# A change to a kernel

A Trainium2 kernel in raw Bass. Each change is traced through the code before it is run; then its result is given, and at the end why.

## The inputs

From the reference program:

~~~python
D_MODEL = 2048
BATCH = 1
SEQ = 256
DEPTH = 1
DEC_BATCH = 8
DEC_SEQ = 1
PAST_LEN = 2048
PAGE_SIZE = 128
D_CONV = D_MODEL // 2
CONV_W = 3
N_HEADS = 8
DK = D_MODEL // 32
DV = 2 * DK
QK_W = N_HEADS * 2 * DK
V_W = N_HEADS * DV
ROT_DIM = DK // 4
ROPE_THETA = 500000.0
N_MEM = 256
MEM_HEADS = 4
MEM_HD = D_MODEL // 8
CROSS_W = MEM_HEADS * MEM_HD
N_BRANCH = 3
N_KEYS = 128
N_EXPERTS = N_KEYS * N_KEYS
PEER_HEADS = 8
PEER_TOPK = 16
D_KEY = 256
Q_BLOCK = 128
PEER_BLOCK = 128
EPS = 1e-6
NEG_INF = -1e30
IN_WIDTHS = (D_CONV, D_CONV, D_CONV, QK_W, QK_W, V_W, CROSS_W, N_BRANCH * D_MODEL)
IN_COLS = sum(IN_WIDTHS)
SPLIT_POINTS = tuple(int(s) for s in np.cumsum(IN_WIDTHS)[:-1])
kernel_name = "hybrid_conv_diffattn_mem_peer_step"
~~~

The reference program's inputs, by name, type and shape:

~~~text
x_prompt: float32 [1, 256, 2048]
x_sample: float32 [8, 1, 2048]
mem_prompt: float32 [1, 256, 2048]
cache_k: float32 [1, 160, 128, 8, 128]
cache_v: float32 [1, 160, 128, 8, 128]
page_table: int32 [8, 16]
state_conv: float32 [1, 8, 2, 1024]
cache_mem_k: float32 [1, 8, 256, 4, 256]
cache_mem_v: float32 [1, 8, 256, 4, 256]
norm1_w: float32 [1, 2048]
w_in: float32 [1, 2048, 13312]
conv_w: float32 [1, 3, 1024]
q_norm_w: float32 [1, 64]
k_norm_w: float32 [1, 64]
lambda_q1: float32 [1, 64]
lambda_k1: float32 [1, 64]
lambda_q2: float32 [1, 64]
lambda_k2: float32 [1, 64]
subln_w: float32 [1, 128]
mem_norm_w: float32 [1, 2048]
w_mem_kv: float32 [1, 2048, 2048]
mq_norm_w: float32 [1, 256]
mk_norm_w: float32 [1, 256]
w_conv_out: float32 [1, 1024, 2048]
w_diff_out: float32 [1, 1024, 2048]
w_cross_out: float32 [1, 1024, 2048]
w_o: float32 [1, 2048, 2048]
norm2_w: float32 [1, 2048]
w_peer_q: float32 [1, 2048, 2048]
sub_keys: float32 [1, 2, 128, 128]
peer_u: float32 [1, 16384, 2048]
peer_v: float32 [1, 16384, 2048]
~~~

## The kernel

This version passes the check below. Parts that the changes do not touch are left out, as marked.

~~~python
from contextlib import ExitStack, contextmanager
import numpy as np
import concourse.bass as bass
from concourse import mybir
F32 = mybir.dt.float32
I32 = mybir.dt.int32
U32 = mybir.dt.uint32
ALU = mybir.AluOpType
ACT = mybir.ActivationFunctionType
X = mybir.AxisListType.X
ds = bass.ds
P = 128
D = 2048
KC = D // P
TP, TS = 256, 8
NT = TP + TS
DC = D // 2
BC = DC // P
HEADS, DK, DV = 8, 64, 128
# ... lines 20 to 22 left out
NKEY, PH, TOPK = 128, 8, 16
# ... lines 24 to 26 left out
BLK = 256
NR = 2
TILES = [(0, P), (P, P), (TP, TS)]
class Steps:
    def __init__(self, eng, sem):
        self.eng, self.sem, self.base, self.k = eng, sem, 0, 0
    def run(self, ins):
        ins.then_inc(self.sem, 1)
        self.k += 1
    def settle(self):
        self.eng.wait_ge(self.sem, self.base + self.k)
    def reach(self, k):
        self.eng.wait_ge(self.sem, self.base + k)
    def __call__(self, ins):
        self.run(ins)
        self.settle()
    @contextmanager
    def loop(self, n, per):
        base, k = self.base, self.k
        with self.eng.Fori(0, n) as i:
# ... lines 47 to 50 left out
def build(nc, A, O):
# ... lines 52 to 57 left out
    gate_col = [7 * 1024, 7 * 1024 + 2 * D, 7 * 1024 + D]
    cache_k = A["cache_k"][0].rearrange("n t h d -> (n t) (h d)")
    cache_v = A["cache_v"][0].rearrange("n t h d -> (n t) (h d)")
    cmem_k = A["cache_mem_k"][0].rearrange("b m h d -> (b m) (h d)")
    cmem_v = A["cache_mem_v"][0].rearrange("b m h d -> (b m) (h d)")
# ... lines 63 to 69 stand in the diff
            return ctx.enter_context(nc.sbuf_tensor("sb_" + name, shape, dt))
        def sem(name):
            return ctx.enter_context(nc.semaphore(name))
        ps = ctx.enter_context(nc.psum_tensor("ps", [P, 8, 512], F32))
        wring = sb("wring", [P, NR, KC, BLK])
# ... lines 75 to 91 left out
        cflat = conv[:, :, :].rearrange("p a b -> p (a b)")
        PART = 8
        temp = [ring4[:, :, :].rearrange("p a b -> p (a b)"), bregion[:, :]]
        x_rows, h2_rows = rows[:, :, 0:D], rows[:, :, D:2 * D]
# ... lines 96 to 101 left out
        scores = cflat[:, 0:3 * 2 * PH * NKEY].rearrange("p (t n) -> p t n", t=3)
# ... lines 103 to 117 left out
        idx_flat = rt[:, 1824:2208].bitcast(I32)
        gates = rt[:, 2208:2592].rearrange("p (t n) -> p t n", t=3)
        uidx = rt[:, 2824:2824 + 4 * TOPK].bitcast(I32).rearrange("p (s n) -> p s n", s=4)
        sidx, sgate = rt[:, 2624:2632].bitcast(I32), rt[:, 2632:2640]
        act_a, act_g, wexp = [rt[:, n:n + 4 * TOPK].rearrange("p (s n) -> p s n", s=4) for n in (1024, 1088, 1152)]
        own_a, own_g = rt[:, 1216:1224], rt[:, 1224:1232]
        own_shifted, own_idx_f = rt[:, 1232:1360], rt[:, 1360:1488]
        wz = rt[:, 2736:2800].rearrange("p (b c) -> p b c", b=TS)
        denom = rt[:, 2800:2824]
        diag = rt[:, 3072:3584].rearrange("p (s n) -> p s n", s=4)
        zero512 = rt[:, 3584:4096]
        score_rest = cs_rows[:, 0:2 * NKEY].rearrange("p (c n) -> p c n", c=2)
        cand, cand_rest, hot = [cs_rows[:, n:n + 256] for n in (256, 512, 768)]
        UR, ER = 4, 8
        w_slots = [wring[:, r].rearrange("p k n -> p (k n)")[:, h * D:(h + 1) * D] for r in range(NR) for h in range(2)]
# ... lines 133 to 139 stand in the diff
        PV = 2 + PAGES - DP
        weighed = work[:, 0:DC]
        own_heads = [sq_mkv[0:n, o:o + DC] for n, o in ((MH, 2 * DC), (HEADS, 3 * DC))]
        ident = sb("ident", [P, P])
# ... lines 144 to 158 left out
        tmpm = small[:, 0:3, :].rearrange("p a b -> p (a b)")[:, 0:NT]
        names = """consts x_in x_clear mem_in cols_in st_in small_in lam_in rope_in pt_in x_ss x_scaled xT_full xT_taken
            cols_full cols_ready st_full chunk_full chunk_taken tr_full rows_taken kprod_ready
            scores_clear q_ready qk_stored q_scratch kpage_used token_done conv_ready cs_full cs_rows
# ... lines 163 to 172 stand in the diff
        w_landed = [sem(f"w_landed{i}") for i in range(NR)]
        bw_landed = [sem(f"bw_landed{i}") for i in range(NR)]
        k_landed = [sem(f"k_landed{i}") for i in range(8)]
        v_landed = [sem(f"v_landed{i}") for i in range(VR + DR)]
# ... lines 177 to 193 stand in the diff
        def _(sp):
            sp.dma_start(colrows[0:16, :], A["norm1_w"][0].rearrange("(k p) -> k p", p=P)).then_inc(s["cols_in"], 16)
            sp.dma_start(colrows[16:32, :], A["mem_norm_w"][0].rearrange("(k p) -> k p", p=P)).then_inc(s["cols_in"], 16)
            sp.dma_start(colrows[32:56, :], A["conv_w"][0].rearrange("w (k p) -> (w k) p", p=P)).then_inc(s["cols_in"], 16)
            sp.dma_start(colrows[56:72, :], A["norm2_w"][0].rearrange("(k p) -> k p", p=P)).then_inc(s["cols_in"], 16)
            sp.dma_start(x_rows[:, 0:2, :], A["x_prompt"][0].rearrange("(t p) d -> p t d", p=P)).then_inc(s["x_in"], 16)
            sp.dma_start(x_rows[0:TS, 2, :], A["x_sample"].rearrange("b t d -> (b t) d")).then_inc(s["x_in"], 16)
            def fetch(r, src, col):
                sp.dma_start(wring[:, r], src[:, :, ds(col, BLK)]).then_inc(w_landed[r], 16)
            def stream(n, src, col, c0, before):
                for r in range(NR):
                    if before:
                        sp.wait_ge(s[before[0]], before[1] - 2 * (NR - 1 - r))
                    fetch(r, src, col + r * BLK)
                with sp.Fori(0, n // NR - 1) as i:
                    for r in range(NR):
                        sp.wait_ge(s["chunk_full"], i * (2 * NR) + (c0 + 2 * r + 2))
# ... lines 211 to 214 left out
            def gate_weights(b, n, r, i=0):
                sp.wait_ge(s["y_full"], i * (2 * NR) + (16 * b + 2 * n - 2))
                fetch(r, w_in, i * (NR * BLK) + (gate_col[b] + n * BLK))
            def branch_weights(b, n, r, i=0):
                sp.dma_start(bwring[:, r], w_br[b][:, :, ds(i * (NR * BLK) + n * BLK, BLK)]).then_inc(bw_landed[r], 16)
            for b in range(3):
                if b == 0:
                    for r in range(NR):
                        sp.wait_ge(s["chunk_full"], C_O - 2 * (NR - 1 - r))
                        fetch(r, w_in, gate_col[b] + r * BLK)
                    sp.wait_ge(s["chunk_full"], C_O)
# ... lines 226 to 232 left out
                    sp.wait_ge(s["attn_done"], 2)
# ... lines 234 to 238 left out
                else:
# ... lines 240 to 242 left out
                    with sp.Fori(0, 8 // NR - 1) as i:
                        for r in range(NR):
                            gate_weights(b, NR + r, r, i)
                            branch_weights(b, NR + r, r, i)
            stream(8, w_o, 0, C_O, ("y_full", 48))
            stream(8, w_pq, 0, C_PQ, ("chunk_full", C_PQ))
            sp.wait_ge(s["y_ready"], 1)
# ... lines 250 to 258 stand in the diff
            pool.sem_inc(s["kpage_used"], 8)
            pool.sem_inc(s["vpage_used"], VR)
# ... lines 261 to 267 stand in the diff
            pool.dma_start(st_rows, A["state_conv"][0].rearrange("b t c -> (b t) c")).then_inc(s["st_in"], 16)
            for dst, name in ((qn_w, "q_norm_w"), (kn_w, "k_norm_w"), (mq_w, "mq_norm_w"), (mk_w, "mk_norm_w")):
                pool.dma_start(dst[:, :], A[name][0:1, :].to_broadcast([P, dst.shape[1]])).then_inc(s["small_in"], 16)
            pool.dma_start(sub_w[:, :], A["subln_w"].rearrange("a p -> p a")).then_inc(s["small_in"], 16)
            for j, name in enumerate(("lambda_q1", "lambda_k1", "lambda_q2", "lambda_k2")):
                pool.dma_start(lam4[:, j, :], A[name][0:1, :].to_broadcast([P, DK])).then_inc(s["lam_in"], 16)
            pool.dma_start(h2_rows[:, 0:2, :], A["mem_prompt"][0].rearrange("(t p) d -> p t d", p=P)).then_inc(s["mem_in"], 16)
            pool.dma_start(rope[:, :, :], rope_tab).then_inc(s["rope_in"], 16)
            st(nc.gpsimd.memset(ident[:, :], 0.0))
            st(nc.gpsimd.affine_select(out=ident[:, :], in_=ident[:, :], compare_op=ALU.not_equal, fill=1.0, base=0,
# ... lines 278 to 286 left out
            def load_pages(i, g):
                par, half = g // 4 % 2, g % 2
                if g % 4 == 0:
                    b = i * 2 + g // 4
                    pool.wait_ge(s["token_done"], i * 2 + (g // 4 + 1))
                    pool.dma_start(qb[:, par, :], q_dram[ds(b, 1), :].to_broadcast([P, DC])).then_inc(qb_landed[par], 16)
# ... lines 293 to 316 left out
            with pool.Fori(0, TS // 2) as i:
                for par in range(2):
                    b = i * 2 + par
                    pool.wait_ge(s["token_done"], i * 2 + (TS + par + 1))
                    pool.dma_start(qb[:, par, :], mq_dram[ds(b, 1), :].to_broadcast([P, DC])).then_inc(qb_landed[par], 16)
# ... lines 322 to 331 left out
            pool.dma_start(O["conv_prompt"][0, 0], cs[0:2, :]).then_inc(s["conv_stored"], 16)
            pool.dma_start(O["conv_sample"][0, :, 1, :], cs[2:2 + TS, :]).then_inc(s["conv_stored"], 16)
            pool.dma_start(O["conv_sample"][0, :, 0, :], A["state_conv"][0, :, 1, :]).then_inc(s["conv_stored"], 16)
# ... lines 335 to 341 left out
            for c, name in ((0, "mem_k_prompt"), (1, "mem_v_prompt")):
                pool.dma_start(O[name][0, 0].rearrange("(t p) h d -> p t (h d)", p=P),
# ... lines 344 to 346 left out
            with pool.Fori(0, TS) as b:
# ... lines 348 to 363 left out
            pool.dma_start(x_rows[:, 0:2, :], A["x_prompt"][0].rearrange("(t p) d -> p t d", p=P)).then_inc(s["x_again"], 16)
            pool.dma_start(x_rows[0:TS, 2, :], A["x_sample"].rearrange("b t d -> (b t) d")).then_inc(s["x_again"], 16)
            st(nc.gpsimd.iota(iota_i, pattern=[[1, TOPK]], base=0, channel_multiplier=0))
            pool.sem_inc(s["consts"], 1)
            pool.wait_ge(s["mkv_stored"], 32)
            pool.wait_ge(s["conv_stored"], 48)
# ... lines 370 to 377 stand in the diff
            def gather_u(n, idx):
                pool.wait_ge(s["u_used"], n + 1)
                gather(peer_u, u_slots[n % UR], idx, u_landed[n % UR])
# ... lines 381 to 415 stand in the diff
            mm = nc.tensor.matmul
            pe.wait_ge(s["consts"], 1)
            pe.wait_ge(s["cols_in"], 64)
            nc.tensor.transpose(ps[:, 0, 0:72], colrows, ident[0:72, 0:72]).then_inc(s["cols_full"], 1)
            pe.wait_ge(s["st_in"], 16)
            for j in range(BC):
                last = nc.tensor.transpose(ps[:, 1, j * 16:(j + 1) * 16], ring4[0:16, 0, j * P:(j + 1) * P], ident[0:16, 0:16])
            last.then_inc(s["st_full"], 1)
            def transpose_rows(src, k, bank, tiles):
                for t, (first, n) in enumerate(tiles):
                    last = nc.tensor.transpose(ps[:, bank, first:first + n], src[0:n, t, k * P:(k + 1) * P], ident[0:n, 0:n])
                return last
            pe.wait_ge(s["x_scaled"], 1)
            for k in range(KC):
                if k >= 4:
                    pe.wait_ge(s["xT_taken"], k - 3)
                transpose_rows(x_rows, k, 4 + k % 4, TILES).then_inc(s["xT_full"], 1)
            pe.wait_ge(s["xT_taken"], KC)
            def chunk(r, c, n, rhs):
                pe.wait_ge(s["chunk_taken"], n + 1)
                for k in range(KC):
                    last = mm(ps[:, (2 * r + c) % 4, 0:NT], wring[:, r, k, c * P:(c + 1) * P], rhs[:, k, :], start=(k == 0), stop=(k == KC - 1))
                last.then_inc(s["chunk_full"], 1)
            def linear(g0, n_blocks, c0, rhs, turn=None):
                with pe.Fori(0, n_blocks // NR) as i:
                    for r in range(NR):
                        pe.wait_ge(w_landed[r], i * 16 + 16 * (g0 // NR + 1))
# ... lines 443 to 449 left out
            def turner(c0, m0):
                def turn(q, m):
                    pe.wait_ge(s["chunk_taken"], m + (c0 + 4 + 1))
                    pe.wait_ge(s["rows_taken"], m + (m0 + 1))
                    for t, (first, n) in enumerate(TILES):
                        last = nc.tensor.transpose(ps[0:n, 4 + q % 2, t * P:(t + 1) * P], zst[:, q % 2, first:first + n], ident[:, :])
                    last.then_inc(s["tr_full"], 1)
# ... lines 457 to 460 left out
            for k in range(KC):
                pe.wait_ge(s["xT_taken"], KC + k - 3)
                transpose_rows(h2_rows, k, 4 + k % 4, TILES[0:2]).then_inc(s["xT_full"], 1)
# ... lines 464 to 466 left out
            def conv_state():
                pe.wait_ge(s["conv_ready"], 1)
                pe.wait_ge(s["rows_taken"], 32 + 2)
                for j in range(BC):
                    last = nc.tensor.transpose(ps[0:2 + TS, 4 + j // 4, (j % 4) * P:(j % 4 + 1) * P], conv[:, BC + j, TP - 2:NT], ident[:, :])
                last.then_inc(s["cs_full"], 1)
            def own_scores():
                pe.wait_ge(s["self_in"], 1)
                mm(ps[:, 7, 0:P], ones[0:TS, :], small[0:TS, 0, :], start=True, stop=True).then_inc(s["self_full"], 1)
            def turn_maxima(m, n):
                pe.wait_ge(s["max_full"], m + 1)
                nc.tensor.transpose(ps[0:n, 5, 0:P], small[:, 1, 0:n], ident[:, :]).then_inc(s["max_diag"], 1)
            def spread_maxima(m, n):
                pe.wait_ge(s["mb_full"], m + 1)
                mm(ps[:, 6, 0:n], ones[0:n, :], small[0:n, 2, 0:n], start=True, stop=True).then_inc(s["max_diag"], 1)
            def sum_partitions(m, n):
                pe.wait_ge(s["sum_in"], m + 1)
                mm(ps[:, 7, 0:n], ones[:, :], small[:, 1, 0:n], start=True, stop=True).then_inc(s["sum_full"], 1)
            with pe.Fori(0, 8 // NR) as i:
                for r in range(NR):
                    pe.wait_ge(w_landed[r], i * 16 + 16 * (G_MEM // NR + 1))
                    for t in range(2):
                        pe.wait_ge(s["chunk_taken"], i * (2 * NR) + (C_MEM + 2 * r + t + 1))
                        for k in range(KC):
                            last = mm(ps[:, 2 * r + t, 0:BLK], memT[:, k, t * P:(t + 1) * P], wring[:, r, k, :], start=(k == 0), stop=(k == KC - 1))
# ... lines 492 to 495 left out
            def gate_chunk(b, r, c, q, operand, between=None, ready=None):
                pe.wait_ge(s["gate_done"], q + 1)
                for k in range(KC):
                    last = mm(ps[:, c, 0:NT], wring[:, r, k, c * P:(c + 1) * P], hT[:, k, :], start=(k == 0), stop=(k == KC - 1))
# ... lines 500 to 506 left out
                for k in range(BC):
                    last = mm(ps[:, 2, 0:NT], bwring[:, r, k, c * P:(c + 1) * P], operand[:, k, :], start=(k == 0), stop=(k == BC - 1))
# ... lines 509 to 530 left out
            def attention(n_heads, base, w):
# ... lines 532 to 534 left out
                with pe.Fori(0, n_heads // 2) as i:
                    for u in range(2):
                        pe.wait_ge(s["attn_staged"], i * 2 + (base + u + 1))
                        for o in range(2):
                            for f in range(halves):
                                for t in range(2):
                                    last = nc.tensor.transpose(
# ... lines 542 to 544 left out
                    for u in range(2):
                        pe.wait_ge(s["qk_T"], i * 2 + (base + u + 1))
                        T = temp[u][:, 6 * w:6 * w + 1024]
                        for t in range(2):
                            if halves == 1:
                                for c in range(2):
                                    last = mm(flat(u)[:, s0 + (2 * c + t) * 256:s0 + (2 * c + t + 1) * 256],
                                              T[c * DK:(c + 1) * DK, t * P:(t + 1) * P], T[c * DK:(c + 1) * DK, 256:512], start=True, stop=True)
                            else:
                                for f in range(2):
                                    last = mm(flat(u)[:, s0 + t * 256:s0 + (t + 1) * 256], T[:, f * 256 + t * P:f * 256 + (t + 1) * P],
                                              T[:, 512 + f * 256:512 + (f + 1) * 256], start=(f == 0), stop=(f == 1))
                        last.then_inc(s["s_full"], 1)
                    for u in range(2):
                        pe.wait_ge(s["p_ready"], i * 2 + (base + u + 1))
                        p0, step = (6 * w + 512, 512) if halves == 1 else (6 * w + 1024, 256)
                        for k in range(2):
                            for t in range(2):
                                last = nc.tensor.transpose(flat(u)[:, a0 + k * 256 + t * P:a0 + k * 256 + (t + 1) * P],
                                                           temp[u][:, p0 + t * step + k * P:p0 + t * step + (k + 1) * P], ident[:, :])
                        last.then_inc(s["at_full"], 1)
                    for u in range(2):
                        pe.wait_ge(s["at_ready"], i * 2 + (base + u + 1))
                        t0 = 6 * w + 512 + 1024 if halves == 1 else 6 * w + 1024 + 512
                        for f in range(halves):
                            for k in range(2):
                                last = mm(flat(u)[:, a0 + f * 256:a0 + (f + 1) * 256], temp[u][:, 4 * w + k * w + f * P:4 * w + k * w + (f + 1) * P],
# ... lines 572 to 577 left out
            for h in range(HEADS):
                last = mm(ps[:, 3, 128 + h * TS:128 + (h + 1) * TS], rows[0:TS, 2, 2 * DC + h * DV:2 * DC + (h + 1) * DV],
                          selfA[0:TS, h, :], start=True, stop=True)
            def values(i, k, n):
# ... lines 582 to 587 left out
                if n < 2:
                    bank, w, first, final = 6, am_now[k % 2][:, n, :], n == 0, n == 1
                else:
                    bank, w, first, final = 4, a_now[k % 2][:, n - 2, :] if n < PV else ones[:, 0:HEADS], n == 2, n == PV
                if n == 0:
                    pe.wait_ge(s["sums_masked"], i * 8 + (2 * k + 1))
                for q in range(2):
                    last = mm(ps[0:w.shape[1], bank + q, :], w, block[:, q * 512:(q + 1) * 512], start=first, stop=final)
                last.then_inc(s["vpage_used" if n < PV else "weighed_used"], 1)
            def columns(i, k, kind):
                pe.wait_ge(s["sums_masked"], i * 8 + (2 * k + kind + 2))
                src = own_heads[kind]
                n = src.shape[0]
                for h in range(BC):
                    last = mm(ps[:, 3, ds(i * (4 * BC) + ((1 - kind) * 64 + k * BC + h), 1)], src[:, h * P:(h + 1) * P], ones[0:n, 0:1], start=True, stop=True)
                last.then_inc(s["columns_done"], 1)
# ... lines 604 to 619 left out
            def branch(b, g0, n, operand, ready):
                with pe.Fori(0, n // NR) as i:
                    for r in range(NR):
                        g = g0 // NR + b * (8 // NR)
                        pe.wait_ge(w_landed[r], i * 16 + 16 * (G_GATE // NR + g + 1))
                        pe.wait_ge(bw_landed[r], i * 16 + 16 * (g + 1))
                        for c in range(2):
                            gate_chunk(b, r, c, i * (2 * NR) + (16 * b + 2 * g0 + 2 * r + c), operand, ready=ready)
            branch(1, 0, 4, oT_mem, "vo_ready")
            pe.wait_ge(s["sub_in"], 1)
            for h in range(HEADS):
                if h >= 4:
                    pe.wait_ge(s["sub_taken"], h - 3)
                mm(ps[:, 4 + h % 4, 0:NT], ones[:, :], sq_mkv[:, h * NT:(h + 1) * NT], start=True, stop=True).then_inc(s["sub_full"], 1)
            branch(1, 4, 4, oT_mem, "vo_ready")
            branch(2, 0, 8, oT_diff, "sub_scaled")
            pe.wait_ge(s["merge_ready"], 1)
            linear(G_O, 8, C_O, merged, turner(C_O, R_O))
            pe.wait_ge(s["x1_rows"], 1)
            for k in range(KC):
                if k >= 4:
                    pe.wait_ge(s["h2T_taken"], k - 3)
                transpose_rows(x_rows, k, 4 + k % 4, TILES).then_inc(s["h2T_full"], 1)
            pe.wait_ge(s["h2T_taken"], KC)
            pe.wait_ge(s["sk_in"], 16)
            for c in range(2):
                last = nc.tensor.transpose(ps[:, 6, c * P:(c + 1) * P], sk_rows[:, c, :], ident[:, :])
            last.then_inc(s["sk_full"], 1)
            pe.wait_ge(s["sk_ready"], 1)
            def score(q, m):
                pe.wait_ge(s["chunk_taken"], m + (C_PQ + 4 + 1))
                pe.wait_ge(s["rows_taken"], m + (R_PQ + 1))
                for t, (first, n) in enumerate(TILES):
                    last = mm(ps[0:n, 4 + q % 2, t * P:(t + 1) * P], zst[:, q % 2, first:first + n], skT[:, q % 2, :], start=True, stop=True)
                last.then_inc(s["tr_full"], 1)
            linear(G_PQ, 8, C_PQ, hT, score)
            pe.wait_ge(s["rows_taken"], 64 + 2)
            pe.wait_ge(s["chunk_taken"], 104 + 4)
            pe.wait_ge(s["zero_ready"], 1)
            def add_zero(t, start, stop):
                n = TILES[t][1]
# ... lines 661 to 694 stand in the diff
            A_ = nc.scalar.activation
            act.sem_inc(s["chunk_taken"], 4)
            act.sem_inc(s["gate_done"], 2)
            junk = cflat[:, 0:D]
# ... lines 699 to 707 left out
            square_sums([(t, x_rows[0:n, t, :], n) for t, (_, n) in enumerate(TILES)])
# ... lines 709 to 719 left out
            square_sums([(3 + t, h2_rows[:, t, :], P) for t in range(2)])
# ... lines 721 to 770 left out
                act.sem_inc(s["gate_done"], 1)
# ... lines 772 to 819 left out
            act.wait_ge(s["y_full"], PART)
# ... lines 821 to 823 left out
            def gates_of(first, n, staged=False):
                with st.loop(n // 4, 12 if staged else 4) as i:
                    for q in range(4):
                        if staged:
                            w = PAGES * HEADS
                            act.wait_ge(s["columns_done"], i * 8 + (2 * q + 2))
                            st.run(A_(zst[:, q % 2, 0:w], Ad_f[:, ds(i * (4 * w) + q * w, w)], ACT.Copy))
                            st(A_(zst[:, q % 2, w:w + 2 * MH], Sm_f[:, ds(i * (8 * MH) + q * 2 * MH, 2 * MH)], ACT.Copy))
                            act.sem_inc(s["weights_staged"], 1)
                        act.wait_ge(s["gate_full"], i * 4 + (first + q + 1))
                        act.wait_ge(s["y_taken"], i * 4 + (first + q + 1))
                        st(A_(sg[:, q % 2, :], ps[:, q % 2, 0:NT], ACT.Sigmoid))
                        act.sem_inc(s["gate_done"], 1)
# ... lines 837 to 841 left out
            for k in range(KC):
                act.wait_ge(s["h2T_full"], k + 1)
                st(A_(hT[:, k, :], ps[:, 4 + k % 4, 0:NT], ACT.Copy, scale=cols[:, 56 + k:57 + k]))
                act.sem_inc(s["h2T_taken"], 1)
            act.wait_ge(s["x1_rows"], 1)
            square_sums([(t, x_rows[0:n, t, :], n) for t, (_, n) in enumerate(TILES)])
# ... lines 848 to 851 left out
            def activations(g):
                act.wait_ge(s["a_in"], g + 1)
                st(A_(act_g[:, g % 4, :], act_a[:, g % 4, :], ACT.Gelu))
                act.sem_inc(s["a_out"], 1)
            def winners(g):
                t, at = g // PH, slice(g % PH * TOPK, (g % PH + 1) * TOPK)
                act.wait_ge(s["gate_in"], g + 1)
                st(A_(win_v[:, t, at], shifted[:, at], ACT.Exp, scale=stat[:, t:t + 1]))
                act.sem_inc(s["gate_out"], 1)
            def own_winners():
                act.wait_ge(s["own_gate_in"], 1)
                st(A_(win_v[:, 2, :], own_shifted, ACT.Exp, scale=stat[:, 2:3]))
                act.sem_inc(s["own_gate_out"], 1)
            def own_activations():
# ... lines 866 to 902 stand in the diff
            V = nc.vector
            TT, TSC, STT, CP, RED, REC = V.tensor_tensor, V.tensor_scalar, V.scalar_tensor_tensor, V.tensor_copy, V.tensor_reduce, V.reciprocal
            def signal(name, n=1):
                dve.sem_inc(s[name], n)
# ... lines 907 to 910 left out
            signal("y_taken", 2)
# ... lines 912 to 920 left out
            st.run(CP(cols[:, :], ps[:, 0, 0:72]))
            dve.wait_ge(s["st_full"], 1)
            st(CP(stT[:, :, :], ps[:, 1, 0:P].rearrange("p (a b) -> p a b", a=BC)))
            signal("cols_ready")
            def row_factors(n, ap):
                dve.wait_ge(s["x_ss"], n)
                st(TSC(ap, ap, 1.0 / D, EPS, ALU.mult, ALU.add))
# ... lines 928 to 930 left out
            for t, (_, n) in enumerate(TILES):
                st.run(TSC(x_rows[0:n, t, :], x_rows[0:n, t, :], stat[0:n, t:t + 1], None, ALU.mult))
# ... lines 933 to 935 left out
            for t in range(2):
                st.run(TSC(h2_rows[:, t, :], h2_rows[:, t, :], stat[:, 3 + t:4 + t], None, ALU.mult))
# ... lines 938 to 944 left out
            def rows_from(n_chunks, m0, out, add=False):
                with st.loop(n_chunks // 4, 8) as i:
                    for q in range(4):
# ... lines 948 to 950 left out
                        own = ps[0:TS, 4 + q % 2, 2 * P:3 * P]
# ... lines 952 to 1307 left out
            def route(t, h):
                if t == 0:
                    dve.wait_ge(s["rows_taken"], R_PQ + 2 + 2 * h + 2)
                else:
                    dve.wait_ge(s["rows_taken"], R_PQ + 2 + 2 * PH)
                halves = []
                for c in range(2):
                    m = 2 * h + c
                    a = slice(m * TOPK, (m + 1) * TOPK)
                    halves.append((top_v[:, t, a], top_i[:, t, a], scores[:, t, m * NKEY:(m + 1) * NKEY], score_rest[:, c, :]))
                best16(halves)
                a = 2 * h * TOPK
                v1, v2 = top_v[:, t, a:a + TOPK], top_v[:, t, a + TOPK:a + 2 * TOPK]
                st(TT(cand.rearrange("p (a b) -> p a b", a=TOPK), v1.unsqueeze(2).broadcast_to([P, TOPK, TOPK]),
                      v2.unsqueeze(1).broadcast_to([P, TOPK, TOPK]), ALU.add))
                at = slice(h * TOPK, (h + 1) * TOPK)
                best16([(win_v[:, t, at], win_p[:, t, at], cand, cand_rest)])
                square = [P, TOPK, TOPK]
                hot3 = hot.rearrange("p (a b) -> p a b", a=TOPK)
                st.run(CP(top_f, top_i[:, t, a:a + 2 * TOPK]))
                for half, (op, arg) in enumerate(((ALU.logical_shift_right, 4), (ALU.bitwise_and, 15))):
                    part, found = [ap[:, half * TOPK:(half + 1) * TOPK] for ap in (part_f, pick)]
                    st(V.tensor_single_scalar(part_i, win_p[:, t, at], arg, op))
                    st(CP(part, part_i))
                    st(TT(hot3, part.unsqueeze(2).broadcast_to(square), iota_f.unsqueeze(1).broadcast_to(square), ALU.is_equal))
                    st(TT(hot3, hot3, top_f[:, half * TOPK:(half + 1) * TOPK].unsqueeze(1).broadcast_to(square), ALU.mult))
                    st(RED(found, hot3, X, ALU.add))
                numbers = (own_idx_f if t == 2 else idx_f)[:, at]
                st(STT(numbers, pick[:, 0:TOPK], float(NKEY), pick[:, TOPK:2 * TOPK], ALU.mult, ALU.add))
                st(CP(idx_all[:, t, at], numbers))
            def route_next(g):
                t, h = g // PH, g % PH
                route(t, h)
                signal("idx_ready")
                at = slice(h * TOPK, (h + 1) * TOPK)
                if t:
                    dve.wait_ge(s["gate_out"], g - PH + 1)
                st(TT(shifted[:, at], win_v[:, t, at], win_v[:, t, h * TOPK:h * TOPK + 1].broadcast_to([P, TOPK]), ALU.subtract))
                signal("gate_in")
            def shift_own():
                wv = win_v[:, 2, :].rearrange("p (h n) -> p h n", n=TOPK)
                st(TT(own_shifted.rearrange("p (h n) -> p h n", n=TOPK), wv, wv[:, :, 0:1].broadcast_to([P, PH, TOPK]), ALU.subtract))
                signal("own_gate_in")
            def own_gates():
                dve.wait_ge(s["own_gate_out"], 1)
                wv = win_v[:, 2, :].rearrange("p (h n) -> p h n", n=TOPK)
                sums = denom[:, 0:PH]
                st(RED(sums, wv, X, ALU.add))
                st(REC(sums, sums))
                st(TT(gates[:, 2, :].rearrange("p (h n) -> p h n", n=TOPK), wv, sums.unsqueeze(2).broadcast_to([P, PH, TOPK]), ALU.mult))
                signal("sT_in")
            def weigh(g):
                t, at = g // PH, slice(g % PH * TOPK, (g % PH + 1) * TOPK)
                dve.wait_ge(s["gate_out"], g + 1)
                total = denom[:, 8:9]
                st(RED(total, win_v[:, t, at], X, ALU.add))
                st(REC(total, total))
                dve.wait_ge(s["a_out"], g + 1)
                if g >= 4:
                    dve.wait_ge(s["diag_ready"], (g - 3) * TOPK)
                st(STT(wexp[:, g % 4, :], win_v[:, t, at], total, act_g[:, g % 4, :], ALU.mult, ALU.mult))
                signal("w_ready")
            def dot(n, h2, out):
# ... lines 1371 to 1417 stand in the diff
         ("conv_sample", (1, 8, 2, 1024))]
def rope_table():
    half = DK // 8
    freq = np.float32(500000.0) ** (-np.arange(half, dtype=np.float32) / np.float32(half))
# ... lines 1422 to 1425 left out
def kernel(**inputs):
# ... lines 1427 to 1429 left out
    arrays, A, O = {}, {}, {}
    for name, a in list(inputs.items()) + [("rope_tab", rope_table())]:
        a = np.ascontiguousarray(a)
        arrays[f"in_{name}_dram"] = a
        A[name] = nc.dram_tensor(f"in_{name}_dram", a.shape, mybir.dt.from_np(a.dtype), kind="ExternalInput").ap()
    for name, shape in _OUTS:
        O[name] = nc.dram_tensor(f"out_{name}_dram", shape, F32, kind="ExternalOutput").ap()
    build(nc, A, O)
    r = run_bass_kernel_spmd(nc, [arrays], core_ids=[0])
    return tuple(r.results[0][f"out_{name}_dram"] for name, _ in _OUTS)
~~~

## The check

Each version is built for the chip and then run in the instruction-level simulator with its race detector on. The run must end, and the outputs must be finite and agree with the reference within bounds. A version can fail by a data race, a semaphore race, a deadlock, NaN or inf, wrong values, a read of memory that it has not written, or a refusal by the build. The simulator fills memory that was never written with NaN and refuses most reads of bytes that still belong to an earlier tile.

## Change 1, to the kernel above

~~~diff
--- before.py
+++ after.py
@@ -63,7 +63,6 @@
     peer_u, peer_v = A["peer_u"][0], A["peer_v"][0]
     q_dram = nc.dram_tensor("q_rows_scratch", [TS, DC], F32, kind="Internal").ap()
     mq_dram = nc.dram_tensor("mq_rows_scratch", [TS, DC], F32, kind="Internal").ap()
-    h2_dram = nc.dram_tensor("h2_rows_scratch", [TS, D], F32, kind="Internal").ap()
     ctx = ExitStack()
     with ctx:
         def sb(name, shape, dt=F32):
@@ -133,7 +132,6 @@
         hflat = hT[:, :, :].rearrange("p k n -> p (k n)")
         u_slots = [bregion[:, 0:D], bregion[:, D:2 * D], mkv[:, 0, :], work]
         e_slots = w_slots + [hflat[:, 0:D], hflat[:, D:2 * D], oflat[:, 0:D], oflat[:, D:2 * D]]
-        hb = [cflat[:, 0:D], cflat[:, 2 * D:3 * D]]
         VR, DR = 4, 2
         v_slots = [rows[:, t, c * DC:(c + 1) * DC] for t in range(2) for c in range(3)]
         DP = 6
@@ -163,10 +161,10 @@
             conv_stored sqrt_in sqrt_out mk_ready mkv_stored self_full self_in max_full max_diag mb_full
             exp_in exp_out sum_in sum_full a_ready attn_staged tt_full qk_T s_full sm_ready exp_ready
             p_ready at_full at_ready o_full attn_done vpage_used vo_ready sub_in sub_full sub_scaled
-            gate_full gate_done y_full y_taken merge_ready x_again h2_ready h2T_full h2T_taken h2_scratch
+            gate_full gate_done y_full y_taken merge_ready x_again h2_ready h2T_full h2T_taken
             sk_in sk_full sk_ready gate_in gate_out idx_ready sT_full sT_in u_used a_in a_out w_ready
-            own_idx_ready own_gate_in own_gate_out own_a_in own_a_out own_w_ready
-            diag_ready v_used yo_full y_ready y_stored hb_used zero_ready dve_done act_done pool_done
+            own_idx_ready own_gate_in own_gate_out own_a_in own_a_out own_w_ready spread_full spread_used y_part
+            diag_ready v_used yo_full y_ready y_stored zero_ready dve_done act_done pool_done
             n2_in lam_pre lam_exp x1_rows n2_ss sums_free weights_staged dpage_used weighed_ready
             weighed_used sums_masked columns_done sub_taken gather_turn loop_turn""".split()
         s = {n: sem(n) for n in names}
@@ -177,17 +175,28 @@
         qb_landed = [sem(f"qb_landed{i}") for i in range(2)]
         u_landed = [sem(f"u_landed{i}") for i in range(4)]
         e_landed = [sem(f"e_landed{i}") for i in range(ER)]
-        hb_landed = [sem(f"hb_landed{i}") for i in range(2)]
         G_QKV, G_CONV, G_MEM, G_GATE, G_O, G_PQ = 0, 16, 28, 36, 60, 68
         C_QKV, C_CONV, C_MEM, C_O, C_PQ = 0, 32, 56, 72, 88
         R_QKV, R_O, R_PQ = 0, 32, 48
-        SLOTS = 2 * PH * TOPK + TS
-        OWN, OWN_ROUTED = 14, 9
-        OWN0 = OWN * TOPK
-        def first_slot(g):
-            return g * TOPK + (TS if g >= OWN else 0)
+        PICKS = 2 * PH * TOPK
+        OWN_ROUTED, OWN_HEAD = 5, 7
+        U_SLOTS, V_SLOTS = PICKS + TS, PICKS + TS - PH
+        V_LEAD, V_LEFT = 28, 12
+        def dots_after(g, j):
+            m = g * TOPK + j + 1 - OWN_HEAD * TOPK
+            return max(0, min(TS, m // 4))
+        def u_slot(g, j):
+            return g * TOPK + j + dots_after(g, j - 1)
+        def own_u_slot(b):
+            return u_slot(OWN_HEAD + b // 4, 4 * (b % 4) + 3) + 1
+        def v_slot(g, j):
+            if g == 2 * PH - 1:
+                return g * TOPK + TS + j // 2
+            return g * TOPK + j + (TS if g >= PH else 0)
+        def own_v_slot(b):
+            return PH * TOPK + b
         def v_before(n):
-            return 0 if n < 2 * TOPK else (n - 2 * TOPK + 1) * (SLOTS - 20) // (SLOTS - 2 * TOPK)
+            return max(0, (n - V_LEAD + 1) * (V_SLOTS - V_LEFT) // (U_SLOTS - V_LEAD))
         selfA = small[:, 4, 64:128].rearrange("p (h b) -> p h b", h=HEADS)
         block = ctx.enter_context(nc.Block())
         @block.sync
@@ -250,9 +259,10 @@
             sp.dma_start(O["y_prompt"][0, 0:P, :], x_rows[:, 0, :]).then_inc(s["y_stored"], 16)
             sp.wait_ge(s["y_ready"], 2)
             sp.dma_start(O["y_sample"].rearrange("b t d -> (b t) d"), x_rows[0:TS, 2, :]).then_inc(s["y_stored"], 16)
-            sp.wait_ge(s["y_ready"], 3)
-            sp.dma_start(O["y_prompt"][0, P:2 * P, :], x_rows[:, 1, :]).then_inc(s["y_stored"], 16)
-            sp.wait_ge(s["y_stored"], 48)
+            for q in range(4):
+                sp.wait_ge(s["y_part"], q + 1)
+                sp.dma_start(O["y_prompt"][0, P:2 * P, q * 512:(q + 1) * 512], x_rows[:, 1, q * 512:(q + 1) * 512]).then_inc(s["y_stored"], 16)
+            sp.wait_ge(s["y_stored"], 96)
         @block.gpsimd
         def _(pool):
             st = Steps(pool, s["pool_done"])
@@ -261,7 +271,6 @@
             pool.sem_inc(s["dpage_used"], DR)
             pool.sem_inc(s["u_used"], UR)
             pool.sem_inc(s["v_used"], ER)
-            pool.sem_inc(s["hb_used"], 2)
             pool.sem_inc(s["token_done"], 2)
             pool.dma_start(pt[:, :], A["page_table"].rearrange("(a b) n -> a (b n)", a=1)).then_inc(s["pt_in"], 16)
             st_rows = ring4[0:2 * TS, 0, :]
@@ -370,8 +379,6 @@
             pool.wait_ge(s["sub_scaled"], 1)
             pool.dma_start(n2_w, A["norm2_w"][0:1, :].to_broadcast([P, D])).then_inc(s["n2_in"], 16)
             pool.dma_start(sk_rows, A["sub_keys"][0].rearrange("c k d -> k c d")).then_inc(s["sk_in"], 16)
-            pool.wait_ge(s["h2_ready"], 1)
-            pool.dma_start(h2_dram, h2_rows[0:TS, 2, :]).then_inc(s["h2_scratch"], 16)
             def gather(table, dst, idx, landed):
                 pool.sem_inc(s["gather_turn"], 1)
                 nc.gpsimd.indirect_dma_start(dst, None, table, bass.IndirectOffsetOnAxis(ap=idx, axis=0)).then_inc(landed, 16)
@@ -381,35 +388,43 @@
             def gather_v(n, idx):
                 pool.wait_ge(s["v_used"], n + 1)
                 gather(peer_v, e_slots[n % ER], idx, e_landed[n % ER])
-            def expert_rows(n):
-                if OWN0 <= n < OWN0 + TS:
-                    return sidx[:, n - OWN0:n - OWN0 + 1]
-                m = n if n < OWN0 else n - TS
-                return uidx[:, m // TOPK % 4, m % TOPK:m % TOPK + 1]
-            v = 0
-            for n in range(SLOTS):
-                own = OWN0 <= n < OWN0 + TS
-                m = n if n < OWN0 else n - TS
-                if own:
-                    b = n - OWN0
-                    if b == 0:
-                        pool.wait_ge(s["own_idx_ready"], 1)
-                        pool.wait_ge(s["h2_scratch"], 16)
-                    pool.wait_ge(s["hb_used"], b + 1)
-                    pool.dma_start(hb[b % 2], h2_dram[b:b + 1, :].to_broadcast([P, D])).then_inc(hb_landed[b % 2], 16)
-                elif m % TOPK == 0:
-                    g = m // TOPK
-                    pool.wait_ge(s["idx_ready"], g + 1)
-                    st(nc.gpsimd.tensor_copy(uidx[:, g % 4, :], idx_flat[:, g * TOPK:(g + 1) * TOPK]))
-                gather_u(n, expert_rows(n))
-                while v < v_before(n):
+            def picks(g, j):
+                return uidx[:, g % 4, j:j + 1]
+            def gather_v_rows(first, last):
+                for v in range(first, last):
                     if v == 0:
                         pool.wait_ge(s["chunk_full"], C_PQ + 16)
-                    gather_v(v, expert_rows(v))
-                    v += 1
-            while v < SLOTS:
-                gather_v(v, expert_rows(v))
-                v += 1
+                    if own_v_slot(0) <= v < own_v_slot(TS):
+                        b = v - own_v_slot(0)
+                        gather_v(v, sidx[:, b:b + 1])
+                    else:
+                        m = v if v < own_v_slot(0) else v - TS
+                        g, j = m // TOPK, m % TOPK
+                        if g == 2 * PH - 1:
+                            j *= 2
+                        gather_v(v, picks(g, j))
+            v = 0
+            for g in range(2 * PH):
+                pool.wait_ge(s["idx_ready"], g + 1)
+                st(nc.gpsimd.tensor_copy(uidx[:, g % 4, :], idx_flat[:, g * TOPK:(g + 1) * TOPK]))
+                for j in range(TOPK):
+                    n = u_slot(g, j)
+                    gather_u(n, picks(g, j))
+                    gather_v_rows(v, v_before(n))
+                    v = v_before(n)
+                    if dots_after(g, j) > dots_after(g, j - 1):
+                        b = dots_after(g, j - 1)
+                        if b == 0:
+                            pool.wait_ge(s["own_idx_ready"], 1)
+                        gather_u(n + 1, sidx[:, b:b + 1])
+                        gather_v_rows(v, v_before(n + 1))
+                        v = v_before(n + 1)
+            gather_v_rows(v, v_slot(2 * PH - 1, 0))
+            for j in range(0, TOPK, 2):
+                v = v_slot(2 * PH - 1, j)
+                gather_v_rows(v, v + 1)
+                pool.wait_ge(s["u_used"], U_SLOTS + j // 2 + 1)
+                gather(peer_v, u_slots[(U_SLOTS + j // 2) % UR], picks(2 * PH - 1, j + 1), u_landed[(U_SLOTS + j // 2) % UR])
             pool.wait_ge(s["qk_stored"], 64)
         @block.tensor
         def _(pe):
@@ -661,34 +676,46 @@
                 for q in range(4):
                     last = mm(ps[0:n, 4 * (t % 2) + q, :], zero512[:, 0:n], zero512, start=start, stop=stop, skip_group_check=True)
                 return last
-            def add_heads(g0, n):
-                bank, v0 = 4 * (g0 // PH), first_slot(g0)
-                with pe.Fori(0, n) as g:
-                    for j in range(TOPK):
-                        pe.wait_ge(s["diag_ready"], g * TOPK + (g0 * TOPK + j + 1))
-                        pe.wait_ge(e_landed[(v0 + j) % ER], g * (16 * TOPK // ER) + 16 * ((v0 + j) // ER + 1))
-                        for q in range(4):
-                            last = mm(ps[:, bank + q, :], diag[:, j % 4, :], e_slots[(v0 + j) % ER][:, q * 512:(q + 1) * 512], start=False, stop=False, skip_group_check=True)
-                        last.then_inc(s["v_used"], 1)
+            def add_rows(v, k, t, q_stop=False):
+                pe.wait_ge(s["diag_ready"], k + 1)
+                pe.wait_ge(e_landed[v % ER], 16 * (v // ER + 1))
+                for q in range(4):
+                    last = mm(ps[:, 4 * t + q, :], diag[:, k % 4, :], e_slots[v % ER][:, q * 512:(q + 1) * 512], start=False, stop=q_stop, skip_group_check=True)
+                    if q_stop:
+                        last.then_inc(s["yo_full"], 1)
+                if not q_stop:
+                    last.then_inc(s["v_used"], 1)
+            def spread_row(b):
+                if b == 0:
+                    pe.wait_ge(s["own_idx_ready"], 1)
+                else:
+                    pe.wait_ge(s["spread_used"], b)
+                for q in range(4):
+                    last = mm(ps[:, 4 + q, :], ident[0:TS, b:b + 1].broadcast_to([TS, P]), h2_rows[0:TS, 2, q * 512:(q + 1) * 512], start=True, stop=True)
+                last.then_inc(s["spread_full"], 1)
+            SPREADS = {v_before(own_u_slot(b)) - ER: b for b in range(TS)}
+            TURN = v_before(u_slot(OWN_HEAD - 1, 8)) - ER
             add_zero(0, True, False)
-            add_heads(0, PH)
+            for v in range(PH * TOPK):
+                if v == TURN:
+                    pe.wait_ge(s["sT_in"], 1)
+                    nc.tensor.transpose(ps[:, 4, 0:TS], own_idx_f[0:TS, :], ident[0:TS, 0:TS])
+                    nc.tensor.transpose(ps[:, 4, TS:2 * TS], gates[0:TS, 2, :], ident[0:TS, 0:TS]).then_inc(s["sT_full"], 1)
+                if v in SPREADS:
+                    spread_row(SPREADS[v])
+                add_rows(v, v, 0)
             add_zero(0, False, True).then_inc(s["yo_full"], 1)
+            pe.wait_ge(s["own_w_ready"], 1)
+            for b in range(TS):
+                v = own_v_slot(b)
+                pe.wait_ge(e_landed[v % ER], 16 * (v // ER + 1))
+                for q in range(4):
+                    last = mm(ps[0:TS, 4 + q, :], wz[:, b, :], e_slots[v % ER][:, q * 512:(q + 1) * 512], start=(b == 0), stop=(b == TS - 1))
+                last.then_inc(s["v_used"], 1)
+            pe.wait_ge(s["y_ready"], 2)
             add_zero(1, True, False)
-            add_heads(PH, 3)
-            pe.wait_ge(s["sT_in"], 1)
-            nc.tensor.transpose(ps[:, 0, 0:TS], own_idx_f[0:TS, :], ident[0:TS, 0:TS])
-            nc.tensor.transpose(ps[:, 0, TS:2 * TS], gates[0:TS, 2, :], ident[0:TS, 0:TS]).then_inc(s["sT_full"], 1)
-            add_heads(PH + 3, OWN - PH - 3)
-            pe.wait_ge(s["own_w_ready"], 1)
-            add_zero(2, True, False)
-            for b in range(TS):
-                pe.wait_ge(e_landed[(OWN0 + b) % ER], 16 * ((OWN0 + b) // ER + 1))
-                for q in range(4):
-                    last = mm(ps[0:TS, q, :], wz[:, b, :], e_slots[(OWN0 + b) % ER][:, q * 512:(q + 1) * 512], start=False, stop=False, skip_group_check=True)
-                last.then_inc(s["v_used"], 1)
-            add_zero(2, False, True).then_inc(s["yo_full"], 1)
-            add_heads(OWN, 2 * PH - OWN)
-            add_zero(1, False, True).then_inc(s["yo_full"], 1)
+            for v in range(PH * TOPK + TS, V_SLOTS):
+                add_rows(v, v - TS, 1, q_stop=(v == V_SLOTS - 1))
         @block.scalar
         def _(act):
             st = Steps(act, s["act_done"])
@@ -866,37 +893,36 @@
                 act.wait_ge(s["own_a_in"], 1)
                 st(A_(own_g, own_a, ACT.Gelu))
                 act.sem_inc(s["own_a_out"], 1)
-            def diagonal(g, j):
-                k = g * TOPK + j
+            def diagonal(v):
+                k = v if v < own_v_slot(0) else v - TS
+                g, j = k // TOPK, k % TOPK
+                if g == 2 * PH - 1:
+                    j *= 2
                 if j == 0:
                     act.wait_ge(s["w_ready"], g + 1)
                 if k >= 4:
-                    g4, j4 = (k - 4) // TOPK, (k - 4) % TOPK
-                    act.wait_ge(s["v_used"], ER + first_slot(g4) + j4 + 1)
+                    act.wait_ge(s["v_used"], ER + (k - 4 if k - 4 < own_v_slot(0) else k - 4 + TS) + 1)
                 st(A_(diag[:, k % 4, :], ident[:, :], ACT.Copy, scale=wexp[:, g % 4, j:j + 1]))
                 act.sem_inc(s["diag_ready"], 1)
+            def diagonals(first, last):
+                for v in range(first, last):
+                    if not own_v_slot(0) <= v < own_v_slot(TS):
+                        diagonal(v)
             winners(0)
             v = 0
-            for n in range(SLOTS):
-                for k in range(v, v_before(n)):
-                    if not OWN0 <= k < OWN0 + TS:
-                        m = k if k < OWN0 else k - TS
-                        diagonal(m // TOPK, m % TOPK)
-                v = v_before(n)
-                m = n if n < OWN0 else n - TS
-                if n == OWN0 + TS - 1:
+            for g in range(2 * PH):
+                diagonals(v, v_before(u_slot(g, TOPK - 1)))
+                v = v_before(u_slot(g, TOPK - 1))
+                activations(g)
+                if g + 1 < 2 * PH:
+                    winners(g + 1)
+                if g == OWN_ROUTED:
+                    own_winners()
+                if g == OWN_HEAD + 1:
+                    diagonals(v, v_before(own_u_slot(TS - 1)))
+                    v = v_before(own_u_slot(TS - 1))
                     own_activations()
-                elif not OWN0 <= n < OWN0 + TS and m % TOPK == TOPK - 1:
-                    g = m // TOPK
-                    activations(g)
-                    if g + 1 < 2 * PH:
-                        winners(g + 1)
-                    if g == OWN_ROUTED:
-                        own_winners()
-            for k in range(v, SLOTS):
-                m = k if k < OWN0 else k - TS
-                if not OWN0 <= k < OWN0 + TS:
-                    diagonal(m // TOPK, m % TOPK)
+            diagonals(v, V_SLOTS)
         @block.vector
         def _(dve):
             st = Steps(dve, s["dve_done"])
@@ -1371,47 +1397,64 @@
                 dve.wait_ge(u_landed[n % UR], 16 * (n // UR + 1))
                 st(V.tensor_tensor_reduce(out=u_slots[n % UR], in0=u_slots[n % UR], in1=h2, scale=1.0, scalar=0.0, op0=ALU.mult, op1=ALU.add, accum_out=out))
                 signal("u_used")
-            def add_output(t, k):
+            def own_dot(b):
+                dve.wait_ge(s["spread_full"], b + 1)
+                dot(own_u_slot(b), ps[:, 4:8, :].rearrange("p a b -> p (a b)"), own_a[:, b:b + 1])
+                signal("spread_used")
+            def add_output(t):
                 n = TILES[t][1]
                 y = x_rows[0:n, t, :].rearrange("p (a b) -> p a b", a=4)
-                dve.wait_ge(s["yo_full"], k)
-                st(TT(y, ps[0:n, 4 * (t % 2):4 * (t % 2) + 4, :], y, ALU.add))
+                if t == 0:
+                    dve.wait_ge(s["yo_full"], 1)
+                else:
+                    dve.wait_ge(s["v_used"], ER + own_v_slot(TS - 1) + 1)
+                st(TT(y, ps[0:n, 4 * min(t, 1):4 * min(t, 1) + 4, :], y, ALU.add))
                 signal("y_ready")
             route_next(0)
             for g in range(2 * PH):
-                if g == OWN:
-                    for b in range(TS):
-                        dve.wait_ge(hb_landed[b % 2], 16 * (b // 2 + 1))
-                        dot(OWN0 + b, hb[b % 2], own_a[:, b:b + 1])
-                        signal("hb_used")
-                    signal("own_a_in")
                 for j in range(TOPK):
-                    dot(first_slot(g) + j, h2_rows[:, g // PH, :], act_a[:, g % 4, j:j + 1])
+                    dot(u_slot(g, j), h2_rows[:, g // PH, :], act_a[:, g % 4, j:j + 1])
+                    if dots_after(g, j) > dots_after(g, j - 1):
+                        own_dot(dots_after(g, j - 1))
+                    if j == 0 and g == 2:
+                        weigh(0)
+                    if j == 0 and g == OWN_HEAD:
+                        dve.wait_ge(s["sT_full"], 1)
+                        st.run(CP(sidx, ps[:, 4, 0:TS]))
+                        st(CP(sgate, ps[:, 4, TS:2 * TS]))
+                        signal("own_idx_ready")
                     if j == 3 and g + 1 < 2 * PH:
                         route_next(g + 1)
-                    if j == 6 and g >= 1:
+                    if j == 6 and g >= 2:
                         weigh(g - 1)
-                    if j == 12 and 2 <= g < 2 + PH:
-                        route(2, g - 2)
-                        if g == 2 + PH - 1:
+                    if j in (9, 13) and 2 <= g <= OWN_ROUTED:
+                        route(2, 2 * (g - 2) + j // 13)
+                        if j == 13 and g == OWN_ROUTED:
                             shift_own()
-                    if j == 12 and g == 2 + PH:
+                    if j == 1 and g == OWN_ROUTED + 1:
                         own_gates()
-                    if j == 9 and g == PH + 2:
-                        add_output(0, 1)
-                    if j == 14 and g == 12:
-                        dve.wait_ge(s["sT_full"], 1)
-                        st.run(CP(sidx, ps[:, 0, 0:TS]))
-                        st(CP(sgate, ps[:, 0, TS:2 * TS]))
-                        signal("own_idx_ready")
-                    if j == 9 and g == OWN:
+                    if j == 4 and g == OWN_HEAD + 2:
                         dve.wait_ge(s["own_a_out"], 1)
                         st(TT(wz.rearrange("p b c -> p (b c)")[:, 0:TS * TS:TS + 1], own_g, sgate, ALU.mult))
                         signal("own_w_ready")
+                    if j == 11 and g == OWN_HEAD + 2:
+                        add_output(0)
+                    if j == 1 and g == OWN_HEAD + 3:
+                        add_output(2)
                 signal("a_in")
+                if g == OWN_HEAD + 1:
+                    signal("own_a_in")
             weigh(2 * PH - 1)
-            add_output(2, 2)
-            add_output(1, 3)
+            for j in range(1, TOPK, 2):
+                n = U_SLOTS + j // 2
+                dve.wait_ge(u_landed[n % UR], 16 * (n // UR + 1))
+                st(STT(x_rows[:, 1, :], u_slots[n % UR], wexp[:, (2 * PH - 1) % 4, j:j + 1], x_rows[:, 1, :], ALU.mult, ALU.add))
+                signal("u_used")
+            for q in range(4):
+                y = x_rows[:, 1, q * 512:(q + 1) * 512]
+                dve.wait_ge(s["yo_full"], q + 2)
+                st(TT(y, ps[:, 4 + q, :], y, ALU.add))
+                signal("y_part")
 _OUTS = [("y_prompt", (1, 256, 2048)), ("y_sample", (8, 1, 2048)), ("k_prompt", (1, 1, 256, 8, 128)),
          ("v_prompt", (1, 1, 256, 8, 128)), ("conv_prompt", (1, 1, 2, 1024)), ("mem_k_prompt", (1, 1, 256, 4, 256)),
          ("mem_v_prompt", (1, 1, 256, 4, 256)), ("k_sample", (1, 8, 1, 8, 128)), ("v_sample", (1, 8, 1, 8, 128)),
~~~

### Trace

1. Hunks in order.
   - `h2_dram`, `hb`, `hb_landed`, `hb_used` and `h2_scratch` go; `spread_full`, `spread_used` and `y_part` arrive.
   - Slot arithmetic is new: `u_slot`, `own_u_slot`, `v_slot`, `v_before`.
   - sp stores the last y tile in four parts (`y_part`, total 96 on `y_stored`).
   - Pool interleaves u and v gathers in a new order, and eight V rows of the last group land in `u_slots`.
   - PE: `add_rows`, `spread_row` into banks 4-7, transposes in bank 4 at `TURN`, own rows in banks 4-7, then a wait on `y_ready` 2 before tile 1.
   - ACT: diagonals and activations are reordered.
   - DVE: `own_dot` reads PSUM banks 4-7, the weigh, route and output points move, and the tail changes.

2. Constants. PICKS = 256, U_SLOTS = 264, V_SLOTS = 256. `v_before(n)` = max(0, (n-27)*244//236). `own_u_slot(b)` = 116 + 5b: b=0 gives 116, b=7 gives 151. `u_slot(9,0)` = 152 and `u_slot(10,0)` = 168. The u numbers are contiguous, so the ring of 4 keeps its count.

3. Are the SPREADS keys distinct and inside `range(128)`? `v_before` at 116, 121, ..., 151 gives 92, 97, 102, 107, 112, 117, 123, 128; minus 8 this is 84, 89, 94, 99, 104, 109, 115, 120. All are distinct and below 128. TURN = `v_before(104)` - 8 = 79 - 8 = 71, ahead of 84.

4. Can spread 0 overwrite bank 4 before `sidx` is copied? `spread_row(0)` waits `own_idx_ready`, which DVE raises after both copies settle. Later spreads wait `spread_used` b, raised after the dot. During those dots PE adds into banks 0-3, so no bank is shared.

5. Operands. The stationary `ident[0:TS, b:b+1].broadcast_to([TS, P])` has K = 8 and 128 columns; one-hot weights copy row b to every partition. `own_dot` has one SBUF and one PSUM tensor input, which stays within the Trainium skill's PSUM limit of one PSUM tensor input per VectorE instruction. The outputs are fp32.

6. Removed waits: `h2_ready` on Pool guarded only the removed scratch store. PE reads `h2_rows[0:TS, 2]` after `own_idx_ready`, a much later DVE signal.

7. Is the early phase free of a cycle? DVE at g=7, j=0 waits `sT_full`. PE reaches v=71 with rows of groups up to 4, whose weights come at g=5, j=6; `sT_in` comes at g=6, j=1. At b=3, PE stops at 99 after rows 0..98. Pool after u 131 gathers v up to 106, and v=106 needs `v_used` 107 = 8 + 99 rows, exactly 0..98. That is tight but closed.

8. `uidx` reuse at g=8: group 4 ends at v=79, while v up to 106 has been gathered and its waits show rows up to 98 consumed. At g=12 group 8 ends at v=151, and `v_before(199)` = 177 gives 169 consumed. Both hold once those points are reached.

9. ACT around g=9: `diagonals` runs to `v_before(167)` = 144, so k up to 135. k=132 waits `v_used` >= 8 + 136 + 1 = 145, meaning PE has finished v=136. ACT therefore holds before `activations(9)`. DVE needs `a_out` 10 only at g=10, j=6, so ACT alone makes no cycle if v=136 can proceed.

10. What releases v=136 on PE? After rows 0..127 and eight own rows comes `pe.wait_ge(s["y_ready"], 2)`. Each of those 136 rows raised `v_used` once, and Pool started it at ER = 8, so `v_used` stands at 144.

11. Who brings `y_ready` to 2? `add_output` signals once per call: `add_output(0)` at g = 9, j = 11, then `add_output(2)` under `if j == 1 and g == OWN_HEAD + 3`, i.e. g = 10, j = 1. The latter's own wait, ER + 135 + 1 = 144, is met. However, both sit after `dot(u_slot(g, j), ...)` in the loop body, so `dot(169)` must finish first.

12. Can u row 169 arrive? Pool at g=10, j=0 runs `gather_u(168)`, then `gather_v_rows(v, v_before(168))`. The value is 141*244 = 34404, //236 = 145. The previous trip ended at `v_before(167)` = 34160//236 = 144. So `gather_v(144)` is issued here, before `gather_u(169)`, and does `pool.wait_ge(s["v_used"], 145)`.

13. Check of that count. v=8 waits for 9, one consumed row over the initial 8, so v=144 waits for 137 consumed rows, that is v=136. Its e slot is 144 % 8 = 0, the same as 136 % 8. Only 136 rows precede the `y_ready` wait, and `add_zero` raises nothing on `v_used`.

14. The cycle: Pool holds at `v_used` 145 and has not issued u 169. DVE holds in `dot(169)` on `u_landed[1]` >= 16*43, since 169 % 4 = 1 and 169 // 4 = 42; the earlier rows 1, 5, ..., 165 give only 16*42. PE holds at `y_ready` 2, which DVE raises only after that dot. ACT waits on `v_used` 145 as well. Could another increment meet one of these? On `v_used`, besides the initial 8, only the consuming matmuls count; on `y_ready`, only `add_output`. Nothing printed breaks the circle.

15. Does `add_output(0)` pass beforehand? `yo_full` 1 follows row 127. Its diagonal needs `weigh(7)` at g=8, j=6, and `own_w_ready` comes at g=9, j=4. Pool up to u 168 gathers v only through 143, needing `v_used` 144, which is reachable. Execution thus arrives at the cycle.

16. Remaining places. In the tail, odd picks of group 15 use u slots with numbers 264..271, each waiting `u_used`. `y_stored` totals 32 + 64 = 96. No finding there.

17. Weighing: the cycle at v=144 / u=169 / `y_ready` 2 depends on counts alone, not on timing, so every schedule meets it. No race or illegal operand was found ahead of it. The forecast is a hang with Pool, DVE, PE and ACT waiting on each other.

Verdict before the run: it deadlocks (chance of passing: 3 in 100).

### Result

The version deadlocked.

~~~text
DeadlockException: Deadlock detected!
simulate(): machine quiescent with 24 timeline(s) still parked — deadlock:
  Core 0: PL waits for PE, PE waits for DVE, DVE waits for PL.
  The program has branches, so an instruction said to be still to come may never run.
  Core 0: PL is stuck at I-4016 (EventSemaphore, just before kernel.py:384): v_used (Sem193) is 144 and must be >= 145. PE I-8444 (Matmult, kernel.py:683) would add 1, but comes 8 instructions after I-8435, where PE is stuck; 118 more instructions would add to it.
  Core 0: PE is stuck at I-8435 (Matmult, kernel.py:677): y_ready (Sem195) is 1 and must be >= 2. DVE I-15894 (EventSemaphore, just before kernel.py:1398) would add 1, but comes 4 instructions after I-15888, w
~~~

## Trying a fix

Steps 10 to 14 already found this fault. The message shows Pool at `v_used` 144 against 145, the gather of v=144 from step 12, and PE at `y_ready` 1 against 2, the wait before tile 1. It is cut in the PE entry; DVE inside `dot(169)` fits step 14.

~~~diff
--- before.py
+++ after.py
@@ -1440,5 +1440,5 @@
                     if j == 11 and g == OWN_HEAD + 2:
                         add_output(0)
-                    if j == 1 and g == OWN_HEAD + 3:
+                    if j == 0 and g == OWN_HEAD + 3:
                         add_output(2)
                 signal("a_in")
~~~

`add_output(2)` now follows `dot(168)`, whose row Pool issues before the gather of v=144. Its `v_used` 144 needs only the own rows, gathered by then and released by `own_w_ready` at g = 9, j = 4. `y_ready` 2 then frees PE, Pool and ACT. Later groups recount without a cycle: at g = 15, j = 6, 225 consumed rows suffice against 232 with weights. Risks are tail races or wrong values that the hang hid. Chance of passing: 84 in 100.

The patched version passed the check.

The pass confirms that the patch cures the fault; the patched version was not run on a chip. It gives up no part of the change, but leaves no slack: g = 10, j = 0 is the last trip whose row Pool issues ahead of the blocked gather. In the forecast, "`v_used` 144 needs only the own rows" leaves out rows 0..127, which count too; `yo_full` had already vouched for them.

## Why change 1 failed

A wait that stops the consumer of a ring must be released by a chain that needs nothing queued behind the first gather that waits for that consumer's next row. The rule comes from the code's counts. Before the change PE had no wait on `y_ready`: the own rows went to banks 0-3, tile 1 stayed in banks 4-7, and `add_output(2, 2)` stood after the loop. A chip would hang too: the Trainium skill's page on debugging hangs names unsatisfiable semaphore waits as a cause.

The trace in hindsight. The forecast before the run was right, and by the real cause. Steps 10 to 14 decided it, and their numbers hold when recounted. The result settles step 14's question whether another increment could meet a wait, and step 15's claim that `add_output(0)` passes first, since `y_ready` stood at 1. The pass of the patched version bears out that the order of `add_output(2)` against u row 169 closed the circle. Step 9's claim that ACT also waits for 145 follows from k=132 (8 + 136 + 1); the printed part of the message does not name ACT. Step 17 wrongly counts ACT into the circle: the message's cycle is Pool, PE and DVE, and at the waits of step 14 none of these three waits on ACT. The cycle in steps 10 to 14 is read from printed lines. Step 6 leans partly on left-out ones, since the write of `h2_rows` and the raising of `h2_ready` are not printed.

To carry over. When an in-order gather queue interleaves two rings and a consumer pauses for another engine's signal, compute how far the queue can run on the consumed count at that pause, and check that raising the signal needs no row queued behind the blocked gather.
